# A change to a kernel

A Trainium2 kernel in raw Bass. Each change is traced through the code before it is run; then its result is given, and at the end why.

## The inputs

From the reference program:

~~~python
D_MODEL = 1024
BATCH = 1
SEQ = 512
DEPTH = 2
GRID_W = 64
CTX_LEN = 256
HEAD_DIM = 64
D_MIX = D_MODEL
W_SC = D_MIX // 4
W_CF = D_MIX // 4
W_GA = D_MIX // 4
W_WA = D_MIX - W_SC - W_CF - W_GA
N_HEADS_GA = W_GA // HEAD_DIM
N_KV_GA = N_HEADS_GA // 2
N_HEADS_WA = W_WA // HEAD_DIM
N_KV_WA = N_HEADS_WA // 2
SC_WIDTH = 3
CF_WIDTH = 31
WINDOW = 128
BLOCK = 128
ROPE_THETA = 10000.0
N_GROUPS = 4
N_PER_GROUP = 8
N_EXPERTS = N_GROUPS * N_PER_GROUP
TOP_K = 2
D_EXPERT = D_MODEL // 2
MOE_BLOCK = 128
NORM_EPS = 1e-6
NEG = -1e30
PROJ_SIZES = (W_SC, W_SC, W_SC, 2 * W_CF,
              W_GA, N_KV_GA * HEAD_DIM, N_KV_GA * HEAD_DIM,
              W_WA, N_KV_WA * HEAD_DIM, N_KV_WA * HEAD_DIM)
D_IN = sum(PROJ_SIZES)
kernel_name = 'hybrid_head_group_flow_block'
_drawn_inputs = setup_inputs
def setup_inputs(seed: int = 0) -> dict:
    key = jax.random.key(seed)
    ks = iter(jax.random.split(key, 27))
    L, D = DEPTH, D_MODEL
    def nrm(shape, scale):
        return jax.random.normal(next(ks), shape, jnp.float32) * scale
    def gain(shape):
        return 1.0 + nrm(shape, 0.05)
    return {
        'x': nrm((BATCH, SEQ, D), 1.0),
        'c': nrm((BATCH, D), 1.0),
        'ctx': nrm((BATCH, CTX_LEN, D), 1.0),
        'c_ctx': nrm((D,), 1.0),
        'mod_w': nrm((L, D, 6 * D), 0.5 * D ** -0.5),
        'mod_b': nrm((L, 6 * D), 0.02),
        'norm1_g': gain((L, D)),
        'norm2_g': gain((L, D)),
        'w_in': nrm((L, D, D_IN), D ** -0.5),
        'conv_a_w': nrm((L, SC_WIDTH, W_SC), SC_WIDTH ** -0.5),
        'conv_b_w': nrm((L, CF_WIDTH, W_CF), CF_WIDTH ** -0.5),
        'conv_b_b': nrm((L, W_CF), 0.02),
        'ln_b_g': gain((L, W_CF)),
        'ln_b_b': nrm((L, W_CF), 0.02),
        'qn_c_g': gain((L, HEAD_DIM)),
        'kn_c_g': gain((L, HEAD_DIM)),
        'qn_d_g': gain((L, HEAD_DIM)),
        'kn_d_g': gain((L, HEAD_DIM)),
        'sink_d': nrm((L, N_HEADS_WA), 0.5),
        'w_out': nrm((L, D_MIX, D), D_MIX ** -0.5),
        'rg_w': nrm((L, D, N_GROUPS), D ** -0.5),
        'rg_b': nrm((L, N_GROUPS), 0.01),
        're_w': nrm((L, D, N_EXPERTS), D ** -0.5),
        're_b': nrm((L, N_EXPERTS), 0.01),
        'e_gate': nrm((L, N_EXPERTS, D, D_EXPERT), D ** -0.5),
        'e_up': nrm((L, N_EXPERTS, D, D_EXPERT), D ** -0.5),
        'e_down': nrm((L, N_EXPERTS, D_EXPERT, D), D_EXPERT ** -0.5),
    }
def setup_inputs(seed=0):
    import zlib
    import numpy as np
    out = dict(_drawn_inputs(seed))
    spreads = {}
    factors = {'ctx': 2.824,
     'conv_b_b': 7.803,
     'ln_b_g': 5.269,
     'ln_b_b': 8.0,
     'qn_c_g': 8.0,
     'kn_c_g': 8.0,
     'qn_d_g': 8.0,
     'kn_d_g': 8.0,
     'sink_d': 8.0,
     'rg_b': 52.759,
     're_b': 6.211}
    for name, (base, spread) in spreads.items():
        noise = np.random.default_rng([zlib.crc32(name.encode()), seed]).standard_normal(out[name].shape)
        drawn = base * np.exp(spread * noise) if base else spread * noise
        out[name] = __import__('jax').numpy.asarray(drawn.astype(out[name].dtype))
    for name, factor in factors.items():
        out[name] = (out[name] * factor).astype(out[name].dtype)
    return out
~~~

## The kernel

This version passes the check below. Parts that the changes do not touch are left out, as marked.

~~~python
from contextlib import ExitStack
import concourse.bass as bass
from concourse import mybir
F32 = mybir.dt.float32
I32 = mybir.dt.int32
U32 = mybir.dt.uint32
ACT = mybir.ActivationFunctionType
ALU = mybir.AluOpType
AX = mybir.AxisListType
P = 128
D = 1024
KD = D // P
S = 512
C = 256
DEPTH = 2
XT, CT = S // P, C // P
NT = XT + CT
TOK = S + C
HD = 64
SCALE = HD ** -0.5
W_SC, W_CF, TAPS_A, TAPS_B = 256, 256, 3, 31
NG, NPG = 4, 8
NE = NG * NPG
DE = 512
B = 64
MAXB = NE + 2 * TOK // B
# ... lines 27 to 33 left out
for _name, _width in (("ident", P), ("ones", P), ("before", P), ("mask_prev", P), ("mask_next", P),
                      ("cos", XT * HD), ("sin", XT * HD), ("slot", 2 * B), ("limit", 2 * TOK // B // 2),
                      ("token", NT), ("slot_row", 1), ("half", 1), ("select", 2), ("eps", 1)):
    CONST[_name] = (_at, _width)
    _at += _width
# ... lines 39 to 45 stand in the diff
N_SMALL = _at
N_ROW = 4 * HD + 4 + NG + NE
SLOTS = 6
SLOT = 4096
QKV_UNITS = 2 * NT
QKV_AHEAD = 2
CONV_ORDER = (6, 7, 8, 9, 0, 1, 2, 3, 4, 5)
def steps_before_attention(layer):
# ... lines 54 to 57 left out
    mod = [("mod", n) for n in range(12 * DEPTH)]
    steps, mod = mod[:MOD_FIRST], mod[MOD_FIRST:]
    for n, step in enumerate(conv + qkv):
        beside = 2 if n == 9 else 0 if n in (14, 15, 21) else 1
        steps += [step, *mod[:beside]]
# ... lines 63 to 68 stand in the diff
    if kind == "mod":
        return "mod", n // 12, n % 12 * 512, 512
    if kind == "conv":
        first = 768 if n >= 6 else 512 if n >= 4 else 0
# ... lines 73 to 77 left out
        if chunk_of(layer, step) not in chunks:
            chunks.append(chunk_of(layer, step))
    return chunks + [("w_out", layer, c * 512, 512) for c in range(2)]
CHUNKS = [chunks_before_experts(layer) for layer in range(DEPTH)]
KINDS = ("gate", "up", "down")
HELD = 3
# ... lines 84 to 94 left out
    return sum(EXPERTS_AT[third] for kind, third in PIECES if piece_slot(layer, kind, third) == slot)
def chunk_turn(layer, j):
    slot = chunk_slot(layer, j)
    before = sum(chunks_in(m, slot) + pieces_in(m, slot) for m in range(layer))
# ... lines 99 to 102 left out
def hybrid_flow_block(nc, x, ctx_tokens, conditions, consts, smalls, rows, w_mod, w_in, w_out, w_router,
                      e_gate, e_up, e_down, out):
    stack = ExitStack()
    with stack:
        def sb(name, shape, dt=F32):
            return stack.enter_context(nc.sbuf_tensor(name, shape, dt))
        def sem(name):
            return stack.enter_context(nc.semaphore(name))
        def sems(name):
# ... lines 112 to 117 stand in the diff
        r2 = sb("r2", [P, 6144])
        r3 = sb("r3", [P, 6144])
        const = sb("const", [P, N_CONST])
        small = sb("small", [P, DEPTH, N_SMALL])
# ... lines 122 to 128 stand in the diff
        ln_rstd = sb("ln_rstd", [P, NT])
        qk_sum = sb("qk_sum", [P, 8])
        qk_std = sb("qk_std", [P, 8])
        qk_rstd = sb("qk_rstd", [P, 8])
# ... lines 133 to 135 left out
        nsink = sb("nsink", [P, DEPTH, 4])
        router_w = sb("router_w", [P, KD, NG + NE])
        h1T = r1[:, :].rearrange("p (i k t) -> p i k t", i=NT, k=KD)
        prob = r1[:, 0:1536].rearrange("p (b n) -> p b n", b=2)
# ... lines 140 to 146 stand in the diff
        square = r2[:, 3072:3072 + 1536].rearrange("p (i t) -> p i t", i=2)
        qk = r2[:, 4704:5088]
        qk_tmp = r2[:, 5088:5472]
        late_slots = [r2[:, 0:SLOT], r1[:, 0:SLOT], r3[:, 0:SLOT]]
# ... lines 151 to 156 left out
        xn = r3[:, :].rearrange("p (i n) -> p i n", i=NT)
        v_tok = r3[:, 0:1536].rearrange("p (i n) -> p i n", i=NT)
        qT = r3[:, 1536:4608].rearrange("p (i t) -> p i t", i=4)
        kT = r3[:, 4608:6144].rearrange("p (i t) -> p i t", i=2)
# ... lines 161 to 167 stand in the diff
        g2_block = r1[:, 5120:5632]
        y_pair = [v.rearrange("p (c n) -> p c n", c=2) for v in (
            r1[:, 0:2048], r1[:, 2048:4096], r2[:, 0:2048], r2[:, 2048:4096], r2[:, 4096:6144], r3[:, 4096:6144])]
        def part(first, *dims):
# ... lines 172 to 183 left out
        def sml(layer, name):
            a, n = SMALL[name]
            return small[:, layer, a:a + n]
        ident, ones = cst("ident"), cst("ones")
# ... lines 188 to 194 left out
        ps = stack.enter_context(nc.psum_tensor("ps", [P, 8, 512], F32))
        ps_flat = ps[:, :, :].rearrange("p b n -> p (b n)")
# ... lines 197 to 203 left out
        mod_rows, mod_turned, mod_ready = sem("mod_rows"), sem("mod_turned"), sem("mod_ready")
        xn_ready = sem("xn_ready")
        rms_std = sems("rms_std")
        h1_psum, h1_act, h1_vec = sem("h1_psum"), sem("h1_act"), sem("h1_vec")
        conv_psum, conv_act, conv_mul = sems("conv_psum"), sem("conv_act"), sem("conv_mul")
        pads_ready = sem("pads_ready")
        qkv_psum, qk_square, qk_sums, qk_stds = sem("qkv_psum"), sem("qk_square"), sem("qk_sums"), sem("qk_stds")
        qk_scaled, qk_ready, qkT_psum, qkT_ready = sem("qk_scaled"), sem("qk_ready"), sem("qkT_psum"), sem("qkT_ready")
        conv_done, ln_psum, ln_centred, ln_sq = sems("conv_done"), sem("ln_psum"), sem("ln_centred"), sem("ln_sq")
        ln_stds, ln_rstds, ln_done = sems("ln_stds"), sems("ln_rstds"), sems("ln_done")
# ... lines 214 to 220 stand in the diff
        router_in = sem("router_in")
        route_exp = sems("route_exp")
        chosen, rank_psum, onehots, list_psum, route_done = (sems("chosen"), sems("rank_psum"), sems("onehots"),
                                                             sems("list_psum"), sems("route_done"))
        idx_copied, gathered, scattered = sems("idx_copied"), sems("gathered"), sems("scattered")
        gate_psum, up_psum, silu_ready, hid_ready = sems("gate_psum"), sems("up_psum"), sems("silu_ready"), sems("hid_ready")
        xgT_psum, xgT_ready, hidT_psum, hidT_ready = sems("xgT_psum"), sems("xgT_ready"), sems("hidT_psum"), sems("hidT_ready")
        hidT_second = sems("hidT_second")
        y_psum, y_ready = sems("y_psum"), sems("y_ready")
        y_loaded = [sem(f"y_loaded_tile{i}_") for i in range(NT)]
# ... lines 231 to 235 left out
        def tiles_of(layer):
            return NT if layer == 0 else XT
        def streams_of(layer):
            return [(0, 0, S), (1, S, C)][:2 if layer == 0 else 1]
# ... lines 240 to 247 left out
        def units_of(layer):
            return [(i, g, kv, r) for i in range(tiles_of(layer)) for g in range(2) for kv in range(2) for r in range(2)]
# ... lines 250 to 253 left out
        TAPS_EARLY = 24
# ... lines 255 to 267 stand in the diff
        def mod_bank(n):
            return 5 + n % 2 if n < MOD_CONV else 0
        def turned_bank(n):
            return 7 if n < MOD_CONV else 1
# ... lines 272 to 279 left out
        def _(sp):
# ... lines 281 to 300 left out
            def load_piece(layer, kind, third, e):
                src = experts_of[kind][layer, bass.ds(e, 1), :, :].rearrange("o p n -> p (o n)")
                slot = piece_slot(layer, kind, third)
                sp.dma_start(slot_ap(slot), src).then_inc(slot_in[slot], 16)
            def reload(layer, third, e):
                end = blocks_up_to(e - HELD)
                sp.wait_ge(gate_psum[layer], end)
                load_piece(layer, "gate", third, e)
                sp.wait_ge(up_psum[layer], end)
# ... lines 310 to 315 stand in the diff
                n_chunks = len(CHUNKS[layer])
                for j in range(n_chunks):
                    if j >= SLOTS:
                        sp.wait_ge(*used(layer, j - SLOTS))
                    elif layer:
                        kind, third = PIECES[j]
                        if kind == "gate":
                            end = blocks_up_to(NE // HELD * HELD + third)
                        sp.wait_ge({"gate": gate_psum, "up": up_psum, "down": y_psum}[kind][layer - 1], end)
# ... lines 325 to 329 left out
                for n, (kind, third) in enumerate(PIECES):
                    if n < SLOTS:
                        sp.wait_ge(*used(layer, n_chunks + n - SLOTS))
                    elif n == SLOTS:
                        sp.wait_ge(out_psum[layer], 2 * tiles)
                    elif n == SLOTS + 1:
                        sp.wait_ge(logit_psum[layer], tiles)
                        sp.wait_ge(h2_stored[layer], 16 * tiles)
                    else:
# ... lines 339 to 344 stand in the diff
                for third in range(NE % HELD):
                    reload(layer, third, NE // HELD * HELD + third)
        @block.tensor
        def _(pe):
            def wait_chunk(layer, j):
                pe.wait_ge(slot_in[chunk_slot(layer, j)], 16 * chunk_turn(layer, j))
            def mod_sums(n):
                wait_chunk(0, chunk_index(0, ("mod", n)))
                if n >= 2:
                    pe.wait_ge(mod_rows, n - 1 if n <= MOD_CONV else n)
                w = chunk_ap(0, chunk_index(0, ("mod", n)))
                for k in range(2):
                    for g in range(4):
                        mm = pe.matmul(ps[32 * g:32 * g + 32, mod_bank(n), :], cond[:, 2 * g + k, :], w[:, 2 * g + k, :],
                                       start=(k == 0), stop=(k == 1), tile_position=(0, 32 * g))
                mm.then_inc(mod_psum[n // 12], 1)
# ... lines 361 to 367 stand in the diff
            def h1_transposes(layer, first, end):
                for i in range(first, end):
# ... lines 370 to 373 left out
                    for k in range(KD):
                        at = i % 2 * 1024 + k * P
                        mm = pe.transpose(ps_flat[:, at:at + P], xn[:, i, k * P:(k + 1) * P], ident)
                    mm.then_inc(h1_psum, 1)
# ... lines 378 to 382 left out
            def conv_projection(layer, ct):
# ... lines 384 to 395 left out
                for j, t0, tn in streams_of(layer):
                    for k in range(KD):
                        if layer == 0 and at == 0 and j == 0:
                            h1_slice_ready(k)
                        mm = pe.matmul(ps[:, (ct % 2) * 2 + j, 0:tn], w[:, k, col:col + P],
                                       h1T[:, t0 // P:(t0 + tn) // P, k, :], start=(k == 0), stop=(k == KD - 1))
                mm.then_inc(conv_psum[layer], 1)
            def qk_transposes(layer, u):
                i = u % NT
                pe.wait_ge(qk_ready, QKV_UNITS * layer + u + 1)
                if u >= 2:
# ... lines 407 to 413 stand in the diff
            def qkv_projection(layer, u):
# ... lines 415 to 421 left out
                if u >= 2:
                    pe.wait_ge(qk_scaled, QKV_UNITS * layer + u - 1)
# ... lines 424 to 488 left out
            def weigh(layer, pair, unit):
# ... lines 490 to 496 left out
                for n, t in enumerate(tiles):
                    at = 512 - w + n * P
                    for r in range(2):
                        mm = pe.matmul(ps[r * HD:(r + 1) * HD, 6 + pair % 2, 0:P],
# ... lines 501 to 504 left out
                pe.transpose(ps[:, 6 + pair % 2, P:2 * P], inverse[:, pair % 2, :], ident).then_inc(o_psum[layer], 1)
            def attention(layer):
                units = units_of(layer)
                pe.wait_ge(qkT_ready, QKV_UNITS * layer + NT)
# ... lines 509 to 516 stand in the diff
                for u, unit in enumerate(units):
                    attend(layer, u, unit, last_pT)
                    if u + 2 < len(units):
                        scores(layer, u + 2, units[u + 2])
                    if u % 2:
                        weigh(layer, u // 2, unit)
# ... lines 523 to 539 stand in the diff
                    pe.wait_ge(h2T_ready[layer], i)
                for k in range(KD):
                    mm = pe.transpose(ps_flat[:, 2048 + k * P:2048 + (k + 1) * P], h2_tok[:, i % 2, k * P:(k + 1) * P], ident)
                mm.then_inc(h2T_psum[layer], 1)
            def logits(layer, i):
# ... lines 545 to 547 left out
                for k in range(KD):
                    mm = pe.matmul(ps[:, 6 if i < early_tiles(layer) else 7, i * 36:(i + 1) * 36], h2T[:, i % 2, k, :], router_w[:, k, :],
                                   start=(k == 0), stop=(k == KD - 1))
# ... lines 551 to 560 stand in the diff
                    if i == 0:
                        wait_chunk(layer, n0 + c)
# ... lines 563 to 566 left out
                    w = chunk_ap(layer, n0 + c)
                    for k in range(8):
# ... lines 569 to 579 stand in the diff
                        logits(layer, i - 2)
                logits(layer, tiles - 2)
                h2_transposes(layer, tiles - 1)
                logits(layer, tiles - 1)
            def ranks(layer):
                tiles = tiles_of(layer)
# ... lines 586 to 657 left out
            for layer in range(DEPTH):
                turned = None
                started = False
                for kind, n in steps_before_attention(layer):
# ... lines 662 to 672 left out
                    if kind == "qkv":
                        if layer and n < QKV_AHEAD:
                            h1_transposes(layer, 2 * n, 2 * n + 2)
                        qkv_projection(layer, n)
                        if n in (LN_MEAN, LN_VAR):
# ... lines 678 to 684 stand in the diff
                        if 1 <= n < MOD_FIRST:
                            h1_transposes(0, 2 * n - 2, 2 * n)
                        if n == MOD_CONV:
                            pe.wait_ge(conv_act, 8 * layer + 8)
                            pe.wait_ge(conv_mul, 2 * layer + 2)
                        mod_sums(n)
                        turned = n
# ... lines 692 to 701 stand in the diff
        @block.vector
        def _(ve):
            steps = [0]
            def own(ins):
                steps[0] += 1
# ... lines 707 to 725 stand in the diff
                settle()
                nc.vector.tensor_scalar(xn[:, i, :], xres[:, i, :], rstd[:, i:i + 1], None,
                                        ALU.mult).then_inc(xn_ready, 1)
            def modulate(layer, i):
                ve.wait_ge(h1_psum, NT * layer + i + 1)
                j = 0 if i < XT else 1
                for k in range(KD // 2, KD):
                    at = i % 2 * 1024 + k * P
                    ins = nc.vector.tensor_scalar(h1T[:, i, k, :], ps_flat[:, at:at + P], amp[:, j, k:k + 1],
                                                  mod[:, layer, k, j:j + 1], ALU.mult, ALU.add)
                ins.then_inc(h1_vec, 1)
            def turn_half(i):
                ve.wait_ge(h1_psum, i + 1)
                at = i % 2 * 1024 + 512
                nc.vector.tensor_copy(h1T[:, i, KD // 2:KD, :].rearrange("p k t -> p (k t)"),
                                      ps_flat[:, at:at + 512]).then_inc(h1_vec, 1)
            def tokens_in(layer):
                if layer == 0:
# ... lines 744 to 746 left out
                            turn_half(i - 3)
                    for i in range(NT - 3, NT):
# ... lines 749 to 755 stand in the diff
                        for j, a, b in ((0, 0, XT), (1, XT, NT)):
                            ins = nc.vector.tensor_scalar(h1T[:, a:b, k, :], h1T[:, a:b, k, :], amp[:, j, k:k + 1],
# ... lines 758 to 765 stand in the diff
                    if n - 1 == 4:
# ... lines 767 to 920 left out
            def unit_sum(layer, u, unit):
# ... lines 922 to 929 left out
                nc.vector.reciprocal(inverse[:, u // 2 % 2, u % 2 * HD:(u % 2 + 1) * HD],
                                     total.to_broadcast([P, HD])).then_inc(inv_ready[layer], 1)
            def pair_out(layer, pair, unit):
                i, group, kv, _ = unit
                ve.wait_ge(o_psum[layer], pair + 1)
                own(nc.vector.tensor_copy(inv_rows[:, :], ps[:, 6 + pair % 2, P:2 * P]))
                settle()
                nc.vector.tensor_tensor(catT[:, 4 + 2 * group + kv, i * P:(i + 1) * P], ps[:, 6 + pair % 2, 0:P],
# ... lines 938 to 944 stand in the diff
                    if u % 2 == 0 and u:
                        pair_out(layer, u // 2 - 1, units[u - 1])
                pair_out(layer, len(units) // 2 - 1, units[-1])
            def residual(layer, u):
                tiles = tiles_of(layer)
                c, i = divmod(u, tiles)
# ... lines 951 to 957 stand in the diff
                nc.vector.tensor_tensor(scratch[:, u % 2, :], ps[:, u % 2, :], g1_b[:, j, cols], ALU.mult).then_inc(out_read[layer], 1)
                ve.wait_ge(out_read[layer], u + 1)
                nc.vector.tensor_tensor(xres[:, i, cols], xres[:, i, cols], scratch[:, u % 2, :], ALU.add).then_inc(x_mid[layer], 1)
            def norm2(layer, i):
# ... lines 962 to 968 stand in the diff
                    ve.wait_ge(h2T_psum[layer], i - 1)
                    ve.wait_ge(h2_stored[layer], 16 * (i - 1))
                own(nc.vector.scalar_tensor_tensor(out=h2_tok[:, i % 2, :], in0=xres[:, i, :], scalar=rstd[:, i:i + 1],
                                                   in1=amp2_b[:, j, :], op0=ALU.mult, op1=ALU.mult))
                settle()
                nc.vector.tensor_tensor(h2_tok[:, i % 2, :], h2_tok[:, i % 2, :], sh2_b[:, j, :],
                                        ALU.add).then_inc(h2_ready[layer], 1)
# ... lines 976 to 1129 left out
            def experts(layer):
# ... lines 1131 to 1145 left out
                def weighted(q):
                    if layer == 0:
                        nc.vector.tensor_copy(qk_sum[:, 0:1], list_context[:, bass.ds(q, 1)]).then_inc(g2_ready[layer], 1)
                        ve.wait_ge(g2_ready[layer], 2 * q + 1)
                        nc.vector.scalar_tensor_tensor(out=g2_block, in0=g2_rows[:, 1, :], scalar=qk_sum[:, 0:1],
                                                       in1=g2_rows[:, 0, :], op0=ALU.mult, op1=ALU.add).then_inc(g2_ready[layer], 1)
                        ve.wait_ge(g2_ready[layer], 2 * q + 2)
                def rows_out(q):
                    ve.wait_ge(y_psum[layer], q + 1)
                    nc.vector.tensor_tensor(y_rows, ps[:, 3, :], g2_block if layer == 0 else g2_rows[:, 0, :],
# ... lines 1156 to 1162 stand in the diff
                nc.vector.memset(qk_std[:, 1:2], 0.0).then_inc(y_ready[layer], 1)
                product(0)
# ... lines 1165 to 1180 left out
            for layer in range(DEPTH):
# ... lines 1182 to 1187 left out
                glu_product(layer)
                for tap in range(TAPS_EARLY):
# ... lines 1190 to 1202 stand in the diff
                    if TAPS_EARLY + u < TAPS_B:
# ... lines 1204 to 1206 left out
                    store_qk(layer, u)
                    if u == LN_MEAN:
# ... lines 1209 to 1215 stand in the diff
                    if u > tiles:
                        norm2(layer, u - tiles - 1)
                    residual(layer, u)
                norm2(layer, tiles - 1)
# ... lines 1220 to 1227 left out
        def _(ac):
            steps = [0]
            def own(ins):
                steps[0] += 1
                ins.then_inc(act_step, 1)
            def settle():
                ac.wait_ge(act_step, steps[0])
# ... lines 1235 to 1261 left out
            def modulate_slices():
# ... lines 1263 to 1265 left out
                for k in H1_BY_SCALAR:
                    for j, a, b in ((0, 0, XT), (1, XT, NT)):
                        ins = nc.scalar.activation(h1T[:, a:b, k, :], h1T[:, a:b, k, :], ACT.Identity,
                                                   bias=mod[:, 0, k, j:j + 1], scale=amp[:, j, k:k + 1])
                    ins.then_inc(h1_act, 1)
            def tokens_in(layer):
                for n in range(NT + 1):
                    if n < NT:
                        rms_of_tokens(layer, n)
                    if n >= 1:
# ... lines 1276 to 1283 stand in the diff
                    ac.wait_ge(conv_psum[layer], CONV_AT[ct] + 1)
# ... lines 1285 to 1287 left out
                    for j, t0, tn in streams_of(layer):
                        src = ps[:, i * 2 + j, 0:tn]
                        if ct < 2:
                            ins = nc.scalar.copy(catT[:, i, t0:t0 + tn], src)
# ... lines 1292 to 1347 left out
            def unit_pT(layer, u, unit):
# ... lines 1349 to 1354 left out
                nc.scalar.copy(probT[:, u % 2, 512 - w:TOK], ps_flat[:, 2048 + 512 - w:2048 + TOK]).then_inc(pT_ready[layer], 1)
            def attention(layer):
                units = units_of(layer)
                ac.wait_ge(qkv_psum, QKV_UNITS * layer + QKV_UNITS)
                unit_exp(layer, 0, units[0])
                unit_exp(layer, 1, units[1])
                for u in range(0, len(units), 2):
                    for v in (u, u + 1):
                        unit_pT(layer, v, units[v])
# ... lines 1364 to 1380 stand in the diff
                if i >= 2:
# ... lines 1382 to 1385 left out
                nc.scalar.activation(rstd[:, i:i + 1], ssq[:, i:i + 1], ACT.Sqrt, bias=eps, scale=1.0 / D).then_inc(rms_std[layer], 1)
# ... lines 1387 to 1417 left out
            for layer in range(DEPTH):
# ... lines 1419 to 1421 left out
                for kind, n in steps_before_attention(layer):
# ... lines 1423 to 1439 left out
                    if kind == "qkv":
# ... lines 1441 to 1444 left out
                            ln_roots(layer)
# ... lines 1446 to 1459 stand in the diff
                experts(layer)
        @block.gpsimd
        def _(po):
            count = po.alloc_register("count")
            count_in = po.alloc_register("count_in")
            po.dma_start(xres[:, 0:XT, :], x.rearrange("o (i p) n -> p (o i) n", p=P)).then_inc(latents_in, 16)
            po.dma_start(xres[:, XT:NT, :], ctx_tokens.rearrange("o (i p) n -> p (o i) n", p=P)).then_inc(context_in, 16)
            for layer in range(DEPTH):
                tiles = tiles_of(layer)
# ... lines 1469 to 1474 stand in the diff
                    po.wait_ge(h2_stored[layer], 16 * (i + 1))
                nc.gpsimd.memset(xg, 0.0).then_inc(xg_cleared, 1)
                po.wait_ge(xg_cleared, layer + 1)
                po.wait_ge(route_done[layer], 1)
# ... lines 1479 to 1542 left out
    ac = (token % GRID_W).astype(np.float32)[:, None] * inv
# ... lines 1544 to 1556 left out
def kernel(**inputs):
# ... lines 1558 to 1562 left out
    def by_partition(v):
        return v.reshape(-1, P).T
# ... lines 1565 to 1567 left out
    def columns_by_partition(v, *ends):
        layers = v.shape[0]
        parts = [v[:, :, a:b].reshape(layers, KD, P, b - a).transpose(0, 2, 1, 3).reshape(layers, -1)
                 for a, b in zip((0,) + ends, ends)]
        return _np.concatenate(parts, axis=1)
# ... lines 1573 to 1579 stand in the diff
        ], axis=1))
        rows.append(_np.concatenate([a["qn_c_g"][layer], a["kn_c_g"][layer], a["qn_d_g"][layer], a["kn_d_g"][layer],
# ... lines 1582 to 1603 left out
~~~

## The check

Each version is built for the chip and then run in the instruction-level simulator with its race detector on. The run must end, and the outputs must be finite and agree with the reference within bounds. A version can fail by a data race, a semaphore race, a deadlock, NaN or inf, wrong values, a read of memory that it has not written, or a refusal by the build. The simulator fills memory that was never written with NaN and refuses most reads of bytes that still belong to an earlier tile.

## Change 1, to the kernel above

~~~diff
--- before.py
+++ after.py
@@ -39,7 +39,7 @@
 N_CONST = _at
 SMALL = {}
 _at = 0
-for _name, _width in (("norm1", KD), ("norm2", KD), ("mod_b", 6 * KD), ("conv_a", 2 * TAPS_A),
+for _name, _width in (("norm1", KD), ("mod_b", 2 * KD), ("norm2", 32), ("mod_b_rows", 32), ("conv_a", 2 * TAPS_A),
                       ("conv_b", 2 * TAPS_B), ("conv_bias", 2), ("ln_g", 2), ("ln_b", 2)):
     SMALL[_name] = (_at, _width)
     _at += _width
@@ -63,6 +63,8 @@
         mod = mod[beside:]
     return steps
 MOD_FIRST = 4
+MOD_TURNED = [m * 12 + n for m in range(DEPTH) for n in range(4)]
+MOD_ROWS = [m * 12 + n for m in range(DEPTH) for n in range(4, 12)]
 MOD_CONV = MOD_FIRST + 11
 def chunk_of(layer, step):
     kind, n = step
@@ -112,6 +114,8 @@
             return [sem(f"{name}{layer}") for layer in range(DEPTH)]
         h2_dram = [nc.dram_tensor(f"h2_dram{l}", ((TOK, S)[l] * 2, D // 2), F32, kind="Internal").ap() for l in range(DEPTH)]
         y_dram = [nc.dram_tensor(f"y_dram{l}", ((2 * (TOK, S)[l] + B) * 2, D // 2), F32, kind="Internal").ap() for l in range(DEPTH)]
+        mod_part = [nc.dram_tensor(f"mod_part{l}", (4, 2, 4 * D), F32, kind="Internal").ap() for l in range(DEPTH)]
+        mod_vec = [nc.dram_tensor(f"mod_vec{l}", (2, 4 * D), F32, kind="Internal").ap() for l in range(DEPTH)]
         ring = sb("ring", [P, SLOTS, SLOT])
         xres = sb("xres", [P, NT, D])
         r1 = sb("r1", [P, 6144])
@@ -122,7 +126,8 @@
         row = sb("row", [P, DEPTH, N_ROW])
         cond = sb("cond", [P, KD, 32])
         mod_row = sb("mod_row", [P, 512])
-        mod = sb("mod", [P, DEPTH, 6 * KD, 2])
+        mod = sb("mod", [P, DEPTH, 2 * KD, 2])
+        mod_in = sb("mod_in", [P, 256])
         amp = sb("amp", [P, 2, KD])
         ssq = sb("ssq", [P, NT])
         rstd = sb("rstd", [P, NT])
@@ -140,7 +145,7 @@
         probT = r1[:, 1536:3072].rearrange("p (b n) -> p b n", b=2)
         h2T = r1[:, 0:2048].rearrange("p (b k t) -> p b k t", b=2, k=KD)
         h2_tok = r1[:, 2048:4096].rearrange("p (b n) -> p b n", b=2)
-        scratch = r1[:, 4096:5120].rearrange("p (b n) -> p b n", b=2)
+        g1_b = r1[:, 4096:6144].rearrange("p (j n) -> p j n", j=2)
         catT = r2[:, :].rearrange("p (k t) -> p k t", k=8)
         glu_w = 15 + S + 15 + C + 15
         glu = r2[:, 3072:3072 + 2 * glu_w].rearrange("p (i t) -> p i t", i=2)
@@ -161,7 +166,7 @@
         cx_w = 1 + S + 1 + C + 1
         cx = r3[:, 1536:1536 + 2 * cx_w].rearrange("p (i t) -> p i t", i=2)
         conv_a = r3[:, 4608:6144].rearrange("p (i t) -> p i t", i=2)
-        g1_b = r3[:, 0:2048].rearrange("p (j n) -> p j n", j=2)
+        scratch = r3[:, 0:1024].rearrange("p (b n) -> p b n", b=2)
         amp2_b = r3[:, 2048:4096].rearrange("p (j n) -> p j n", j=2)
         sh2_b = r3[:, 4096:6144].rearrange("p (j n) -> p j n", j=2)
         g2_rows = r1[:, 4096:5120].rearrange("p (j n) -> p j n", j=2)
@@ -214,7 +219,9 @@
         s_psum, neg_max, exp_done, sink_exp = sems("s_psum"), sems("neg_max"), sems("exp_done"), sems("sink_exp")
         pT_psum, pT_ready, o_psum, o_ready = sems("pT_psum"), sems("pT_ready"), sems("o_psum"), sems("o_ready")
         inv_ready = sems("inv_ready")
-        amp_ready, bc_psum, bc_ready = sems("amp_ready"), sems("bc_psum"), sems("bc_ready")
+        amp_ready, bc_ready = sems("amp_ready"), sems("bc_ready")
+        mod_stored, mod_loaded, mod_summed, mod_vec_ready = (sem("mod_stored"), sem("mod_loaded"), sem("mod_summed"),
+                                                             sem("mod_vec_ready"))
         out_psum, out_read, x_mid = sems("out_psum"), sems("out_read"), sems("x_mid")
         h2_ready, h2_stored = sems("h2_ready"), sems("h2_stored")
         h2T_psum, h2T_ready, logit_psum = sems("h2T_psum"), sems("h2T_ready"), sems("logit_psum")
@@ -255,13 +262,15 @@
         CONV_ACT = {ct: n + 1 for n, ct in enumerate(CONV_ORDER[:8])}
         CONV_MUL = {4: 1, 5: 2}
         CONV_AT = {ct: n for n, ct in enumerate(CONV_ORDER)}
-        VECTORS = [("g1", 16, g1_b), ("sh2", 24, sh2_b), ("amp2", None, amp2_b), ("g2", 40, g2_rows)]
+        VECTORS = [("g1", g1_b), ("sh2", sh2_b), ("amp2", amp2_b), ("g2", g2_rows)]
         def bc_list(layer):
-            return [(n, m, dst, j) for n, m, dst in VECTORS for j, _, _ in streams_of(layer)]
+            return [(n, dst, j) for n, (_, dst) in enumerate(VECTORS) for j, _, _ in streams_of(layer)]
         def bc_before(layer, name):
             return [v[0] for v in VECTORS].index(name) * len(streams_of(layer))
-        def bc_bank(b):
-            return 2 + 2 * (b % 2)
+        def turned_before(n):
+            return sum(m < n for m in MOD_TURNED)
+        def stored_before(n):
+            return 16 * sum(m < n for m in MOD_ROWS)
         block = stack.enter_context(nc.Block())
         def chunk_index(layer, step):
             return CHUNKS[layer].index(chunk_of(layer, step))
@@ -310,6 +319,15 @@
                 load_piece(layer, "up", third, e)
                 sp.wait_ge(y_psum[layer], end)
                 load_piece(layer, "down", third, e)
+            def broadcasts(layer, first, end):
+                for b in range(first, end):
+                    n, dst, j = bc_list(layer)[b]
+                    src = mod_vec[layer][j:j + 1, n * D:(n + 1) * D]
+                    if dst is g2_rows:
+                        sp.dma_start(dst[0:HD, j, :], src[:, 0:512].partition_broadcast(HD)).then_inc(bc_ready[layer], 16)
+                        sp.dma_start(dst[HD:P, j, :], src[:, 512:D].partition_broadcast(HD)).then_inc(bc_ready[layer], 16)
+                    else:
+                        sp.dma_start(dst[:, j, :], src.partition_broadcast(P)).then_inc(bc_ready[layer], 16)
             def blocks_up_to(e):
                 return sp.value_load(blk_table[0:1, bass.ds(e + 1, 1)], min_val=1, max_val=MAXB)
             for layer in range(DEPTH):
@@ -339,6 +357,15 @@
                         sp.wait_ge(route_done[layer], 1)
                         sp.wait_ge(gathered[layer], 16)
                     load_piece(layer, kind, third, third)
+                    if n == 3:
+                        sp.wait_ge(qkv_psum, QKV_UNITS * (layer + 1))
+                        sp.wait_ge(mod_vec_ready, 16 * (layer + 1))
+                        broadcasts(layer, 0, bc_before(layer, "sh2"))
+                        sp.wait_ge(o_psum[layer], len(units_of(layer)) // 2)
+                        broadcasts(layer, bc_before(layer, "sh2"), bc_before(layer, "g2"))
+                    if n == SLOTS:
+                        sp.wait_ge(x_mid[layer], 2 * tiles)
+                        broadcasts(layer, bc_before(layer, "g2"), len(bc_list(layer)))
                 with sp.Fori(1, NE // HELD) as turn:
                     for third in range(HELD):
                         reload(layer, third, HELD * turn + third)
@@ -361,7 +388,7 @@
             def mod_turn(n):
                 pe.wait_ge(mod_rows, n + 1)
                 for t in range(4):
-                    at = 8 * n + 2 * t
+                    at = 8 * turned_before(n) + 2 * t
                     mm = pe.matmul(ps[:, turned_bank(n), at:at + 2], mod_row[:, t * P:(t + 1) * P], cst("select"),
                                    start=True, stop=True)
                 mm.then_inc(mod_turned, 1)
@@ -407,7 +434,7 @@
                     pe.wait_ge(qkT_ready, QKV_UNITS * layer + u - 1)
                 elif layer == 0:
                     pe.wait_ge(mod_rows, MOD_CONV)
-                    pe.wait_ge(mod_ready, 3)
+                    pe.wait_ge(mod_ready, 2)
                 for r in range(2 if is_full(layer, i) else 0):
                     pe.transpose(ps[:, 6 + u % 2, r * P:(r + 1) * P], qk[:, r * P:(r + 1) * P], ident)
                 pe.transpose(ps[:, 6 + u % 2, 2 * P:3 * P], qk[:, 256:384], ident).then_inc(qkT_psum, 1)
@@ -509,8 +536,8 @@
                 pe.wait_ge(ln_centred, 3 * layer + 3)
                 scores(layer, 0, units[0])
                 if layer == 0:
-                    mod_turn(12 * DEPTH - 1)
-                    pe.wait_ge(mod_ready, 4)
+                    pe.wait_ge(mod_ready, 3)
+                    pe.wait_ge(mod_rows, 12 * DEPTH)
                 scores(layer, 1, units[1])
                 qk_transposes(layer, QKV_UNITS - 1)
                 last_pT = None
@@ -523,17 +550,6 @@
                     last_pT = (pT_ready[layer], u + 1)
                 pe.wait_ge(o_ready[layer], len(units) // 2)
                 return last_pT
-            def broadcast(layer, b):
-                _, column, _, j = bc_list(layer)[b]
-                if column is None:
-                    pe.wait_ge(amp_ready[layer], 4)
-                if b >= 2:
-                    pe.wait_ge(bc_ready[layer], b - 1)
-                for k in range(KD):
-                    value = amp[:, j, k:k + 1] if column is None else mod[:, layer, column + k, j:j + 1]
-                    mm = pe.transpose(ps_flat[:, bc_bank(b) * 512 + k * P:bc_bank(b) * 512 + (k + 1) * P],
-                                      value.to_broadcast([P, P]), ident)
-                mm.then_inc(bc_psum[layer], 1)
             def h2_transposes(layer, i):
                 pe.wait_ge(h2_ready[layer], i + 1)
                 if i >= 1:
@@ -551,10 +567,6 @@
                 mm.then_inc(logit_psum[layer], 1)
             def out_projection(layer):
                 tiles = tiles_of(layer)
-                nb = bc_before(layer, "g2")
-                sent = len(streams_of(layer))
-                for b in range(sent):
-                    broadcast(layer, b)
                 n0 = [c[0] for c in CHUNKS[layer]].index("w_out")
                 for u in range(2 * tiles):
                     c, i = divmod(u, tiles)
@@ -569,11 +581,6 @@
                         mm = pe.matmul(ps[:, u % 2, :], catT[:, k, i * P:(i + 1) * P], w[:, k, :],
                                        start=(k == 0), stop=(k == 7))
                     mm.then_inc(out_psum[layer], 1)
-                    if sent < nb:
-                        broadcast(layer, sent)
-                        sent += 1
-                        if sent == nb:
-                            pe.wait_ge(bc_ready[layer], nb)
                     if c == 1 and i >= 1:
                         h2_transposes(layer, i - 1)
                     if c == 1 and i >= 2:
@@ -678,7 +685,7 @@
                             ln_sums(layer, 0 if n == LN_MEAN else 1)
                         if n == LN_VAR + 1:
                             ln_spread(layer)
-                    if turned is not None and turned < 12 * DEPTH - 1:
+                    if turned in MOD_TURNED:
                         mod_turn(turned)
                         turned = None
                     if kind == "mod":
@@ -692,10 +699,7 @@
                 last_pT = attention(layer)
                 pe.wait_ge(*last_pT)
                 out_projection(layer)
-                for b in range(bc_before(layer, "g2"), len(bc_list(layer))):
-                    broadcast(layer, b)
                 ranks(layer)
-                pe.wait_ge(bc_ready[layer], len(bc_list(layer)))
                 lists(layer)
                 pe.wait_ge(route_done[layer], 1)
                 experts(layer)
@@ -707,19 +711,31 @@
                 ins.then_inc(vec, 1)
             def settle(back=0):
                 ve.wait_ge(vec, steps[0] - back)
-            def amplitude(layer, name, column, before):
+            def amplitude(layer):
                 for j in range(2):
-                    ins = nc.vector.scalar_tensor_tensor(out=amp[:, j, :], in0=mod[:, layer, column:column + KD, j],
-                                                         scalar=1.0, in1=sml(layer, name), op0=ALU.add, op1=ALU.mult)
+                    ins = nc.vector.scalar_tensor_tensor(out=amp[:, j, :], in0=mod[:, layer, KD:2 * KD, j],
+                                                         scalar=1.0, in1=sml(layer, "norm1"), op0=ALU.add, op1=ALU.mult)
                     ins.then_inc(amp_ready[layer], 1)
-                ve.wait_ge(amp_ready[layer], before + 2)
+                ve.wait_ge(amp_ready[layer], 2)
             def mod_copy(layer, first, end, n, turned):
                 ve.wait_ge(mod_turned, turned)
                 bias = sml(layer, "mod_b")[:, 4 * first:4 * end].unsqueeze(2).to_broadcast([P, 4 * (end - first), 2])
-                at = 8 * (12 * layer + first)
+                at = 8 * (4 * layer + first)
                 nc.vector.tensor_tensor(mod[:, layer, 4 * first:4 * end, :],
                                         ps[:, n, at:at + 8 * (end - first)].rearrange("p (t j) -> p t j", j=2), bias,
                                         ALU.add).then_inc(mod_ready, 1)
+            def mod_sum(layer):
+                ve.wait_ge(mod_loaded, 16 * (layer + 1))
+                for n in (128, 64):
+                    own(nc.vector.tensor_tensor(mod_in[:, 0:n], mod_in[:, 0:n], mod_in[:, n:2 * n], ALU.add))
+                    settle()
+                both = mod_in[:, 0:64].rearrange("p (j e) -> p j e", j=2)
+                own(nc.vector.tensor_tensor(both, both, sml(layer, "mod_b_rows").unsqueeze(1).to_broadcast([P, 2, 32]), ALU.add))
+                settle()
+                scales = both[64:96, :, :]
+                nc.vector.scalar_tensor_tensor(out=scales, in0=scales, scalar=1.0,
+                                               in1=sml(layer, "norm2")[64:96, :].unsqueeze(1).to_broadcast([32, 2, 32]),
+                                               op0=ALU.add, op1=ALU.mult).then_inc(mod_summed, 1)
             def scale_tokens(layer, i):
                 ve.wait_ge(rms_std[layer], i + 1)
                 own(nc.vector.reciprocal(rstd[:, i:i + 1], rstd[:, i:i + 1]))
@@ -749,7 +765,7 @@
                         turn_half(i)
                     mod_copy(0, 0, MOD_FIRST, turned_bank(0), MOD_FIRST)
                     ve.wait_ge(mod_ready, 1)
-                    amplitude(layer, "norm1", KD, 0)
+                    amplitude(layer)
                     ve.wait_ge(h1_act, NT)
                     ve.wait_ge(h1_vec, NT)
                     for k in H1_BY_VECTOR:
@@ -758,8 +774,8 @@
                                                           mod[:, layer, k, j:j + 1], ALU.mult, ALU.add)
                         ins.then_inc(h1_vec, 1)
                     return
-                ve.wait_ge(mod_ready, 4)
-                amplitude(layer, "norm1", KD, 0)
+                ve.wait_ge(mod_ready, 3)
+                amplitude(layer)
                 for n in range(NT + 2):
                     if n < NT:
                         combine(layer - 1, n)
@@ -938,7 +954,11 @@
                                         inv_rows[:, :], ALU.mult).then_inc(o_ready[layer], 1)
             def attention(layer):
                 units = units_of(layer)
+                if layer == 0:
+                    ve.wait_ge(mod_stored, 16 * len(MOD_ROWS))
                 for u, unit in enumerate(units):
+                    if layer == 0 and u in (8, 24):
+                        mod_sum(u // 16)
                     unit_sum(layer, u, unit)
                     if u + 2 < len(units):
                         unit_max(layer, u + 2, units[u + 2])
@@ -951,7 +971,7 @@
                 j = 0 if i < XT else 1
                 ve.wait_ge(out_psum[layer], u + 1)
                 if u == 0:
-                    ve.wait_ge(bc_ready[layer], bc_before(layer, "sh2"))
+                    ve.wait_ge(bc_ready[layer], 16 * bc_before(layer, "sh2"))
                 cols = slice(c * 512, (c + 1) * 512)
                 if u >= 2:
                     ve.wait_ge(x_mid[layer], u - 1)
@@ -962,7 +982,7 @@
                 j = 0 if i < XT else 1
                 ve.wait_ge(rms_std[layer], NT + i + 1)
                 if i == 0:
-                    ve.wait_ge(bc_ready[layer], bc_before(layer, "g2"))
+                    ve.wait_ge(bc_ready[layer], 16 * bc_before(layer, "g2"))
                 own(nc.vector.reciprocal(rstd[:, i:i + 1], rstd[:, i:i + 1]))
                 settle()
                 if i >= 2:
@@ -1156,7 +1176,7 @@
                                             ALU.mult).then_inc(y_ready[layer], 1)
                 ve.wait_ge(xgT_psum[layer], 1)
                 turn_in()
-                ve.wait_ge(bc_ready[layer], len(bc_list(layer)))
+                ve.wait_ge(bc_ready[layer], 16 * (len(bc_list(layer)) + len(streams_of(layer))))
                 if layer == 0:
                     own(nc.vector.tensor_tensor(g2_rows[:, 1, :], g2_rows[:, 1, :], g2_rows[:, 0, :], ALU.subtract))
                 settle()
@@ -1190,13 +1210,12 @@
                     conv_b_tap(layer, tap)
                 conv_a_group(layer)
                 if layer == 0:
-                    mod_copy(0, MOD_FIRST, 12, turned_bank(MOD_FIRST), MOD_CONV)
-                    mod_copy(1, 0, MOD_CONV - 12, turned_bank(MOD_FIRST), MOD_CONV)
+                    mod_copy(1, 0, MOD_CONV - 12, turned_bank(MOD_FIRST), turned_before(MOD_CONV))
                 for u in range(QKV_UNITS):
                     if u == QKV_UNITS - 1:
                         unit_max(layer, 0, units_of(layer)[0])
                         if layer == 0:
-                            mod_copy(1, MOD_CONV - 12, 12, turned_bank(MOD_CONV), 24)
+                            mod_copy(1, MOD_CONV - 12, 4, turned_bank(MOD_CONV), len(MOD_TURNED))
                         unit_max(layer, 1, units_of(layer)[1])
                     if layer == 0 or u >= QKV_AHEAD:
                         rotate(layer, u)
@@ -1209,7 +1228,6 @@
                         ln_centre(layer)
                     if u == LN_VAR:
                         ln_root(layer)
-                amplitude(layer, "norm2", 4 * KD, 2)
                 attention(layer)
                 tiles = tiles_of(layer)
                 for u in range(2 * tiles):
@@ -1276,8 +1294,10 @@
                         modulate(layer, n - 1)
             def mod_sums(n):
                 ac.wait_ge(mod_psum[n // 12], n % 12 + 1)
-                if n >= 1:
-                    ac.wait_ge(mod_turned, n)
+                if n - 1 in MOD_TURNED:
+                    ac.wait_ge(mod_turned, turned_before(n))
+                if n - 1 in MOD_ROWS:
+                    ac.wait_ge(mod_stored, stored_before(n))
                 nc.scalar.copy(mod_row[:, :], ps[:, mod_bank(n), :]).then_inc(mod_rows, 1)
             def conv_copies(layer, tiles):
                 for ct in tiles:
@@ -1364,17 +1384,6 @@
                     if u + 2 < len(units):
                         for v in (u + 2, u + 3):
                             unit_exp(layer, v, units[v])
-            def store_broadcasts(layer, first, end):
-                for b in range(first, end):
-                    _, _, dst, j = bc_list(layer)[b]
-                    ac.wait_ge(bc_psum[layer], b + 1)
-                    at = bc_bank(b) * 512
-                    if dst is g2_rows:
-                        ac.wait_ge(logit_psum[layer], tiles_of(layer))
-                        nc.scalar.copy(dst[0:HD, j, :], ps_flat[0:HD, at:at + 512])
-                        nc.scalar.copy(dst[HD:P, j, :], ps_flat[HD:P, at + 512:at + 1024]).then_inc(bc_ready[layer], 1)
-                    else:
-                        nc.scalar.copy(dst[:, j, :], ps_flat[:, at:at + 1024]).then_inc(bc_ready[layer], 1)
             def norm2(layer, i):
                 tiles = tiles_of(layer)
                 ac.wait_ge(x_mid[layer], tiles + i + 1)
@@ -1446,14 +1455,12 @@
                         if n == LN_VAR + 1:
                             ln_silu(layer)
                 attention(layer)
-                store_broadcasts(layer, 0, bc_before(layer, "g2"))
                 tiles = tiles_of(layer)
                 for i in range(tiles):
                     norm2(layer, i)
                     if i >= 1:
                         store_h2T(layer, i - 1)
                 store_h2T(layer, tiles - 1)
-                store_broadcasts(layer, bc_before(layer, "g2"), len(bc_list(layer)))
                 ac.wait_ge(chosen[layer], 2)
                 nc.scalar.activation(part(1092, NT, NG + 1)[:, 0:tiles, :], part(1062, NT, NG + 1)[:, 0:tiles, :],
                                      ACT.Exp).then_inc(route_exp[layer], 1)
@@ -1469,6 +1476,21 @@
                 if layer:
                     po.wait_ge(logit_psum[layer - 1], tiles_of(layer - 1))
                 po.dma_start(router_w[:, :, :], w_router[layer].rearrange("(k p) n -> p k n", p=P)).then_inc(router_in, 16)
+                if layer == 0:
+                    for n in MOD_ROWS:
+                        po.wait_ge(mod_rows, n + 1)
+                        at = (n % 12 - 4) * 512
+                        po.dma_start(mod_part[n // 12][:, :, at:at + 512].rearrange("g j n -> j g n"),
+                                     mod_row[:, :].rearrange("(g r) n -> r g n", g=4)[0:2]).then_inc(mod_stored, 16)
+                    po.wait_ge(mod_stored, 16 * len(MOD_ROWS))
+                    for m in range(DEPTH):
+                        if m:
+                            po.wait_ge(mod_vec_ready, 16 * m)
+                        po.dma_start(mod_in[:, :].rearrange("p (q e) -> p q e", q=8),
+                                     mod_part[m].rearrange("g j (p e) -> p (g j) e", p=P)).then_inc(mod_loaded, 16)
+                        po.wait_ge(mod_summed, m + 1)
+                        po.dma_start(mod_vec[m].rearrange("j (p e) -> p j e", p=P),
+                                     mod_in[:, 0:64].rearrange("p (j e) -> p j e", j=2)).then_inc(mod_vec_ready, 16)
                 for i in range(tiles):
                     po.wait_ge(h2_ready[layer], i + 1)
                     po.dma_start(h2_dram[layer].rearrange("(t h) n -> t (h n)", h=2)[i * P:(i + 1) * P, :], h2_tok[:, i % 2, :]).then_inc(h2_stored[layer], 16)
@@ -1573,7 +1595,8 @@
     smalls, rows = [], []
     for layer in range(DEPTH):
         smalls.append(_np.concatenate([
-            by_partition(a["norm1_g"][layer]), by_partition(a["norm2_g"][layer]), by_partition(a["mod_b"][layer]),
+            by_partition(a["norm1_g"][layer]), by_partition(a["mod_b"][layer][:2 * D]),
+            _np.pad(a["norm2_g"][layer].reshape(32, 32), ((64, 32), (0, 0))), a["mod_b"][layer][2 * D:].reshape(P, 32),
             a["conv_a_w"][layer].reshape(TAPS_A, 2, P).transpose(2, 1, 0).reshape(P, -1),
             a["conv_b_w"][layer].reshape(TAPS_B, 2, P).transpose(2, 1, 0).reshape(P, -1),
             by_partition(a["conv_b_b"][layer]), by_partition(a["ln_b_g"][layer]), by_partition(a["ln_b_b"][layer]),
~~~

### Trace

1. Inventory, in diff order.
 - `SMALL`: `mod_b` shrinks to 16 columns, `norm2` and `mod_b_rows` become 32 each.
 - New lists `MOD_TURNED` (0-3, 12-15) and `MOD_ROWS` (4-11, 16-23).
 - New DRAM tensors `mod_part` and `mod_vec`; `mod` shrinks, `mod_in` [P, 256] is new.
 - `g1_b` moves to r1[4096:6144], `scratch` to r3[0:1024].
 - `bc_psum` goes; `mod_stored`, `mod_loaded`, `mod_summed` and `mod_vec_ready` come.
 - `VECTORS`, `bc_list`, `turned_before` and `stored_before` change.
 - SP gains `broadcasts`, called at n == 3 and n == SLOTS.
 - PE: `mod_turn` columns, `mod_ready` thresholds, `broadcast` removed.
 - DVE: `amplitude`, `mod_copy`, new `mod_sum`, `bc_ready` thresholds times 16.
 - ACT: `mod_sums` waits, `store_broadcasts` removed.
 - Pool: sixteen stores of `mod_row`, then load, sum and store for each layer.
 - Host packing follows `SMALL`.

2. Turned columns. `mod_turn(n)` writes `at = 8 * turned_before(n) + 2 * t`. For n=0 it is 0; n=3, 24; n=12, 32; n=15, 8*7 = 56 in bank 1. `mod_copy(1, 0, 3, ...)` reads from 8*(4*1+0) = 32 in bank 7, and `mod_copy(1, 3, 4, ...)` reads from 56 in bank 1. They match. `turned_before(15)` is 7, the turns done by then. `mod_ready` gets three increments: layer 0, layer 1's first three, layer 1's last. The new thresholds 2 and 3 agree.

3. Reuse of `mod_row`. Copy n=4 waits `mod_turned` 4; n=5 waits `mod_stored` 16*1; n=12 waits 128; n=13 waits `mod_turned` 5; n=17 waits 144; n=23 waits 16*15 = 240. Pool's store of n is issued after `mod_rows` n+1, and the next copy waits for that store, so two stores are never in flight. Each `mod_stored` threshold can be met by one set of increments only. This closes.

4. PSUM banks. The removed final turn had made PE wait for `mod_rows`; `pe.wait_ge(mod_rows, 12 * DEPTH)` restores it before `scores(layer, 1, ...)`. `pe.wait_ge(mod_ready, 3)` covers DVE's read of bank 1. DVE's last `mod_copy` needs `scores(0)` first, which PE issues before that wait, so there is no cycle.

5. The store's SBUF pattern is `mod_row[:, :].rearrange("(g r) n -> r g n", g=4)[0:2]`. Dim 0 is r (one row, count 2), and dim 1 is g, stepping 32 partitions. The Trainium skill's DMA page says a later dim that steps whole partitions mis-addresses on silicon: it builds and runs, but the step is taken inside the partition. A step of 32*512 elements is 64 KiB along the partition. Whether the simulator takes the flat or the silicon reading does not show in the printed lines. Flat, the values are right: the destination `g j n -> j g n` has the same order. It stays open as a possible F.

6. Arithmetic of `mod_sum`. Loading `g j (p e) -> p (g j) e` puts q = 2g+j at columns 32q. Adding with n=128 folds g 0+2 and 1+3; n=64 folds the rest, leaving [j, e]. Index 32p+e covers 4096 values: g1 on partitions 0-31, sh2 32-63, scale2 64-95, g2 96-127. The `VECTORS` order is the same. `scales = both[64:96]` and `norm2` padded by 64 rows in front agree, and both inputs start at partition 64. `settle()` stands after each step, so read-after-write on DVE is closed. The host slice `mod_b[2 * D:]` reshaped to (P, 32) matches.

7. Load and store of `mod_in`. Pool waits `mod_stored` 256, loads m=0 (`mod_loaded` 16), waits `mod_summed` 1, stores. For m=1 it first waits `mod_vec_ready` 16, so the overwrite follows the store's reading. SP waits `mod_vec_ready` 16 in layer 0 and 32 in layer 1; the second store is issued only after the first has landed. Closed.

8. Progress. SP stops at n == 3 for `qkv_psum`, `mod_vec_ready` and `o_psum`. Chunks up to `w_out` are loaded before any piece, so attention needs nothing later from SP, and `out_projection` only the broadcasts. DVE calls `mod_sum` at u=8 and u=24; Pool reaches the first without needing attention, and for the second it needs only the `mod_sum` at u=8. At n == SLOTS SP waits `x_mid`, whose producers need the broadcasts already issued. No deadlock appears.

9. Memory reuse. `g1_b` over h1T: its last PE readers are covered by `qkv_psum` 12 or 24. amp2 and sh2 over qT and kT: `o_psum` covers the PE reads. `scratch` over `v_tok` is written after `out_psum`, behind `weigh`. `g2_rows` over `g1_b`: `x_mid` at 2*tiles follows the last multiply. Views in left-out lines, such as `inverse` and `inv_rows`, cannot be placed.

10. Space. `small` grows by 24*2*4 = 192 bytes, `mod_in` adds 1024, `mod` loses 512: 704 bytes net. Visible allocations: ring 98304, xres 24576, r1-r3 73728, `const` about 5212, `row` 2368, `router_w` 1152, `cond` 1024, `mod_row` 2048, `small` 1296, `mod_in` 1024, `mod` 256, `amp` 64, and the small statistics about 200. That is about 211250 of about 212992 bytes. Allocations in left-out lines prevent a total, so H remains a small risk.

11. Counts of `bc_ready`. In layer 0, SP sends two g1 DMAs, each adding 16. Then it runs `sp.wait_ge(o_psum[layer], len(units_of(layer)) // 2)` and sends four more for sh2 and amp2 on the same semaphore. DVE's `residual` at u=0 waits `16 * bc_before(layer, "sh2")` = 32. Can other increments meet that 32?

12. Test of that question. Nothing on SP waits for the g1 DMAs before the sh2 ones are issued. `o_psum` is PE's count and implies nothing about g1's DMAs: PE and DVE read no `g1_b` in attention. DVE's wait comes after its last `pair_out`, and o_psum's last increment precedes that, so sh2 and amp2 DMAs may be in flight or landed by then. Their 64 increments can bring the count to 32 with g1 not landed. The Trainium skill's DMA page states that completion is not FIFO per issuing engine, and that two DMAs in flight on one semaphore can pass a wait early. Nothing closes this. In layer 1 the wait is 16 with one g1 DMA and two more behind it: the same fault.

13. Other waits on `bc_ready`. `norm2(0)` waits 96, and g2 DMAs are issued only after `x_mid` 2*tiles, which comes after `norm2(0)`; closed. The experts' wait is 16*(8+2) = 160, all of ten DMAs; layer 1 is 16*(4+1) = 80, all of five. Closed. `h2_stored`, which several DMAs also share, is serialised by `po.wait_ge(h2_stored[layer], 16 * (i + 1))` after each store; the g1 wait lacks this.

14. Weighing. The `bc_ready` threshold for g1 can be met by sh2's or amp2's increments, since no wait for the g1 DMAs stands between the two groups; that is a semaphore race on the ordering alone, even if g1 lands early in time. Behind it stand the partition-stepping source of the `mod_row` store (F or G, depending on the simulator) and tight space. The forecast is a reported semaphore race on `bc_ready`.

Verdict before the run: it fails with a semaphore race (chance of passing: 30 in 100).

### Result

The version was refused by the build.

~~~text
AssertionError: Cannot rearrange SBTensorHandle or PSumTensorHandle across different partitions
  line 1623, in kernel: hybrid_flow_block(nc, *args)
  line 1468, in hybrid_flow_block: @block.gpsimd
  line 1484, in _: mod_row[:, :].rearrange("(g r) n -> r g n", g=4)[0:2]).then_inc(mod_stored, 16)
~~~

## Trying a fix

The build refuses the `mod_row` view at line 1484: `"(g r) n -> r g n"` splits the partition dimension of an SBUF tensor, and `g` then steps 32 partitions outside dim 0. Step 5 of the trace named this line but left its outcome open. The store needs partitions 32g and 32g+1 for four g. A repair has to name them in dim 0 alone, so each g gets its own DMA of `mod_row[32 * g:32 * g + 2, :]`. One chunk then adds 4 * 16 = 64 to `mod_stored`, so `stored_before` and both full-count waits must use 64. The other printed SBUF rearranges keep `p` in front. Step 12's race on `bc_ready` stands behind the refusal; an SP wait between the g1 and sh2 groups closes it.

~~~diff
--- before.py
+++ after.py
@@ -271,5 +271,5 @@
             return sum(m < n for m in MOD_TURNED)
         def stored_before(n):
-            return 16 * sum(m < n for m in MOD_ROWS)
+            return 64 * sum(m < n for m in MOD_ROWS)
         block = stack.enter_context(nc.Block())
         def chunk_index(layer, step):
@@ -362,4 +362,5 @@
                         sp.wait_ge(mod_vec_ready, 16 * (layer + 1))
                         broadcasts(layer, 0, bc_before(layer, "sh2"))
+                        sp.wait_ge(bc_ready[layer], 16 * bc_before(layer, "sh2"))
                         sp.wait_ge(o_psum[layer], len(units_of(layer)) // 2)
                         broadcasts(layer, bc_before(layer, "sh2"), bc_before(layer, "g2"))
@@ -956,5 +957,5 @@
                 units = units_of(layer)
                 if layer == 0:
-                    ve.wait_ge(mod_stored, 16 * len(MOD_ROWS))
+                    ve.wait_ge(mod_stored, 64 * len(MOD_ROWS))
                 for u, unit in enumerate(units):
                     if layer == 0 and u in (8, 24):
@@ -1481,7 +1482,8 @@
                         po.wait_ge(mod_rows, n + 1)
                         at = (n % 12 - 4) * 512
-                        po.dma_start(mod_part[n // 12][:, :, at:at + 512].rearrange("g j n -> j g n"),
-                                     mod_row[:, :].rearrange("(g r) n -> r g n", g=4)[0:2]).then_inc(mod_stored, 16)
-                    po.wait_ge(mod_stored, 16 * len(MOD_ROWS))
+                        for g in range(4):
+                            po.dma_start(mod_part[n // 12][g, :, at:at + 512],
+                                         mod_row[32 * g:32 * g + 2, :]).then_inc(mod_stored, 16)
+                    po.wait_ge(mod_stored, 64 * len(MOD_ROWS))
                     for m in range(DEPTH):
                         if m:
~~~

Each source is now two adjacent partitions, and every wait on `mod_stored` asks for all four DMAs of each chunk before the next chunk is issued; the total is 1024. The new SP wait depends only on g1 DMAs already issued, so it adds no cycle and orders the later increments of `bc_ready`. The SP, PE, DVE and ACT blocks were built before the refusal. Left are unbuilt Pool lines and overlaps with tiles in left-out lines. Chance of passing: 74 in 100.

The patched version passed the check.

The run confirms that the patched version builds and passes, though it was not run on a chip. The four stores cure the refused view, and the 64 per chunk keeps each `mod_stored` wait complete. The added SP wait on `bc_ready` was not tested alone, so neither the race nor its cure is proven by a run. The stores rise from 16 to 64, and SP now holds sh2 and amp2 until g1 has landed.

## Why change 1 failed

The rule that decides the case comes from the message: an SBUF or PSUM handle may not be rearranged across partitions. It is asserted while the Pool block is traced, on the first pass of the `for n in MOD_ROWS` loop, so the DMA is never made. Before the change no printed line split the partition axis of `mod_row`: PE read it through `mod_row[:, t * P:(t + 1) * P]`, which slices only the free axis.

On a chip. The build refuses this version, so no program exists and nothing reaches a chip.

The trace in hindsight. Step 5 quoted the right line and went wrong in its consequence. It took the statement that such a pattern "builds and runs" and left only a question about how the simulator reads it. The build does not bear this out for this form. The trace never asked whether the builder's `rearrange` accepts a split of the partition axis. The SBUF page of the Trainium skill says that a compute operand's partitions come from dim 0 alone, so the view deserved suspicion, though that rule by itself does not say that the builder refuses it. Step 14 placed the line behind the race, and step 10 tied the risk of a refusal only to space. The verdict was right that the version fails, but it named a semaphore race where the build refused the version.

The race of steps 11 and 12 holds as an argument from the printed lines: layer 0's wait for 32 can be met by sh2 or amp2 increments. No run shows what the detector would report of it, since the failing version was never simulated. The patched version does not have it: SP waits until the g1 count is full before it issues the later DMAs, so their increments are ordered after the ones that DVE's wait counts.

To carry over. When a new DMA operand rearranges an SBUF or PSUM tensor, check whether the pattern rearranges across partitions, as it does here by splitting the first axis. Partitions in separate groups can be reached by plain slices of dim 0, with one DMA per group and every wait on its semaphore raised to the new count.
